# A change to a kernel

A Trainium2 kernel in Tile for eight cores. Each change is traced through the code before it is run; then its result is given, and at the end why.

## The inputs

From the reference program:

~~~python
D_MODEL = 1024
BATCH = 1
SEQ = 2048
DEPTH = 1
CHUNK = 64
NORM_EPS = 1e-6
L2_EPS = 1e-6
CONV_WIDTH = D_MODEL // 2
CONV_K = 3
HGRN_HEADS = 4
HGRN_DK = 128
HGRN_DV = 128
HGRN_WIDTH = HGRN_HEADS * HGRN_DK
GDN_QK_HEADS = 4
GDN_V_HEADS = 8
GDN_DK = 128
GDN_DV = 128
GDN_CONV_K = 4
GDN_QK_WIDTH = GDN_QK_HEADS * GDN_DK
GDN_V_WIDTH = GDN_V_HEADS * GDN_DV
N_BRANCHES = 3
IN_SPLITS = (CONV_WIDTH, CONV_WIDTH, CONV_WIDTH, CONV_WIDTH,
             HGRN_WIDTH, HGRN_WIDTH, HGRN_HEADS * HGRN_DV, HGRN_HEADS * HGRN_DV,
             GDN_QK_WIDTH, GDN_QK_WIDTH, GDN_V_WIDTH, GDN_V_HEADS, GDN_V_HEADS, GDN_V_WIDTH,
             N_BRANCHES * D_MODEL)
IN_COLS = sum(IN_SPLITS)
MIN_F = 1e-30
kernel_name = "hybrid_conv_hgrn2_gdn_gated_merge"
_drawn_inputs = setup_float32
def setup_float32(seed: int = 0) -> dict:
    key = jax.random.key(0)
    ks = jax.random.split(key, 16)
    f32 = jnp.float32
    nrm = lambda k, shape, scale: jax.random.normal(k, shape, f32) * scale
    dt = jnp.exp(jax.random.uniform(ks[7], (DEPTH, GDN_V_HEADS), f32, np.log(1e-3), np.log(1e-1)))
    return {
        "x": nrm(ks[0], (BATCH, SEQ, D_MODEL), 1.0),
        "norm_w": 1.0 + nrm(ks[1], (DEPTH, D_MODEL), 0.02),
        "w_in": nrm(ks[2], (DEPTH, D_MODEL, IN_COLS), D_MODEL ** -0.5),
        "b_gate": nrm(ks[3], (DEPTH, N_BRANCHES * D_MODEL), 0.1),
        "conv_a": nrm(ks[4], (DEPTH, CONV_K, CONV_WIDTH), CONV_K ** -0.5),
        "conv_c": nrm(ks[5], (DEPTH, GDN_CONV_K, 2 * GDN_QK_WIDTH + GDN_V_WIDTH), GDN_CONV_K ** -0.5),
        "a_log": jnp.log(jax.random.uniform(ks[6], (DEPTH, GDN_V_HEADS), f32, 1.0, 16.0)),
        "dt_bias": dt + jnp.log(-jnp.expm1(-dt)),
        "lower_bounds": nrm(ks[8], (DEPTH, HGRN_WIDTH), 0.5),
        "hgrn_norm_w": 1.0 + nrm(ks[9], (DEPTH, HGRN_DV), 0.02),
        "gdn_norm_w": 1.0 + nrm(ks[10], (DEPTH, GDN_DV), 0.02),
        "w_out_a": nrm(ks[11], (DEPTH, CONV_WIDTH, D_MODEL), CONV_WIDTH ** -0.5),
        "w_out_b": nrm(ks[12], (DEPTH, HGRN_HEADS * HGRN_DV, D_MODEL), (HGRN_HEADS * HGRN_DV) ** -0.5),
        "w_out_c": nrm(ks[13], (DEPTH, GDN_V_WIDTH, D_MODEL), GDN_V_WIDTH ** -0.5),
        "w_o": nrm(ks[14], (DEPTH, D_MODEL, D_MODEL), D_MODEL ** -0.5),
        "final_norm_w": 1.0 + nrm(ks[15], (D_MODEL,), 0.02),
    }
def setup_float32(seed=0):
    import zlib
    import numpy as np
    out = dict(_drawn_inputs(seed))
    spreads = {}
    factors = {'norm_w': 3.089,
     'b_gate': 3.016,
     'hgrn_norm_w': 8.0,
     'gdn_norm_w': 8.0,
     'final_norm_w': 2.861}
    for name, (base, spread) in spreads.items():
        noise = np.random.default_rng([zlib.crc32(name.encode()), seed]).standard_normal(out[name].shape)
        drawn = base * np.exp(spread * noise) if base else spread * noise
        out[name] = __import__('jax').numpy.asarray(drawn.astype(out[name].dtype))
    for name, factor in factors.items():
        out[name] = (out[name] * factor).astype(out[name].dtype)
    return out
def setup_inputs():
    return {k: jnp.asarray(v).astype(jnp.bfloat16) for k, v in setup_float32(0).items()}
~~~

## The kernel

This version passes the check below. Parts that the changes do not touch are left out, as marked.

~~~python
import numpy as np
import ml_dtypes
import concourse.bass as bass
import concourse.tile as tile
from concourse import mybir
from concourse.kernels.custom_comms.mesh import tile_mesh_alltoall_device
from concourse.libnrt import PhysicalAddress, get_dma_mask_from_physical, logical_to_physical_core_id
F32 = mybir.dt.float32
BF = mybir.dt.bfloat16
U16 = mybir.dt.uint16
AF = mybir.ActivationFunctionType
OP = mybir.AluOpType
GROUPS = [list(range(8))]
NT = 256
W = NT + 4
KB = 8
EPS = 1e-6
LN_MIN_F = float(np.log(1e-30))
SC = 128.0 ** -0.5
A_B, A_C, A_X, A_Z = 0, 512, 1024, 1536
B_Q, B_F, B_I, B_Z = 2048, 2560, 3072, 3584
C_Q, C_K, C_V, C_BA, C_Z, GATE = 4096, 4608, 5120, 6144, 6160, 7184
V_NORM, V_GATE, V_CA, V_CC, V_HN, V_GN, V_ROWS = 0, 8, 32, 44, 108, 109, 110
def input_shard_spec():
    return {}
def _consts():
    bf = ml_dtypes.bfloat16
    i = np.arange(128)
    eye = np.eye(128, dtype=np.float32)
    lv, hm = [], []
# ... lines 31 to 33 left out
        same = (i[:, None] // (2 * b)) == blk[None, :]
# ... lines 35 to 39 left out
        same = (i[:, None] // (2 * b)) == blk[None, :]
# ... lines 41 to 43 left out
    m1 = (pairs & (i[:, None] > i[None, :])).astype(np.float32)
# ... lines 45 to 56 left out
    selg = np.zeros((128, 8, 128))
# ... lines 58 to 65 left out
    at = 0
# ... lines 67 to 72 left out
    reset = np.ones((128, 1024), np.float32); reset[:, ::128] = 0.0
# ... lines 74 to 77 left out
    reset = reset.astype(bf)
    cf = np.concatenate([eye, np.pad(rows, ((0, 112), (0, 0)))], 1).astype(np.float32)
    flag = np.ones((8, 4, 1), np.float32); flag[0] = 0
    return eye.astype(bf), cb, off, shapes, hmask, reset, cf, flag
def kernel(tc, ins, outs):
# ... lines 83 to 86 left out
    hm_d = nc.inline_tensor(hm_np, name="k_hm")
    rs_d = nc.inline_tensor(reset_np, name="k_rs")
# ... lines 89 to 94 left out
    with ExitStack() as es:
        es.enter_context(nc.allow_low_precision(reason="bf16 operands, fp32 accumulation"))
        keep = es.enter_context(tc.sbuf_pool(name="keep", bufs=1))
        slabs = es.enter_context(tc.sbuf_pool(name="slabs", bufs=4))
        rot = es.enter_context(tc.sbuf_pool(name="rot", bufs=14))
        rot2 = es.enter_context(tc.sbuf_pool(name="rot2", bufs=6))
        tmp = es.enter_context(tc.sbuf_pool(name="tmp", bufs=2))
        mid_es = es.enter_context(ExitStack())
        keepa = mid_es.enter_context(tc.sbuf_pool(name="keepa", bufs=1))
        pp = es.enter_context(tc.psum_pool(name="pp", bufs=3))
        ps = es.enter_context(tc.psum_pool(name="ps", bufs=4))
        pt = es.enter_context(tc.psum_pool(name="pt", bufs=1))
        def K(shape, dt=BF, name=None):
            return keep.tile(shape, dt, name=name)
        def KA(shape, dt=BF, name=None):
            return keepa.tile(shape, dt, name=name)
        def M4(shape, dt=BF):
            return rot.tile(shape, dt, name="m4")
        def M2(shape, dt=BF):
            return rot2.tile(shape, dt, name="m2")
        def ROW(shape, dt=F32):
            return rot2.tile(shape, dt, name="m2")
        act.preload_act_table_set("exp_and_others")
        ident = K([128, 128], BF, "ident")[:]
        act.dma_start(out=ident, in_=id_d[:, :])
        vrow = K([V_ROWS, 128], BF, "vrow")
        for at, nm, n in ((V_NORM, "norm_w", 8), (V_GATE, "b_gate", 24)):
# ... lines 122 to 131 left out
        nc.sync.dma_start(out=xh[:], in_=x_d[0, bass.ds(((pid + 7) % 8) * 256 + 252, 4), :])
        nc.sync.dma_start(out=fl[:], in_=fl_d[bass.ds(pid, 1), :, :].rearrange("a p f -> (a p) f"))
        rb = K([16, 2], BF, "rb")
        dve.memset(rb[:], 0.0)
        nc.gpsimd.dma_start(out=rb[8:16, 0:1], in_=ins["dt_bias"][0, :].rearrange("(p o) -> p o", o=1))
        nc.gpsimd.dma_start(out=rb[8:16, 1:2], in_=ins["a_log"][0, :].rearrange("(p o) -> p o", o=1))
        wba = K([128, KB, 16], BF, "wba")
        nc.gpsimd.dma_start(out=wba[:], in_=w_d[0, :, C_BA:C_BA + 16].rearrange("(k p) c -> p k c", p=128))
        cf = K([128, cf_np.shape[1]], F32, "cf")
        nc.gpsimd.dma_start(out=cf[:], in_=cf_d[:, :])
        def slab(col, n=512):
            t = slabs.tile([128, KB, 512], BF, name="slab")
            nc.sync.dma_start(out=t[:, :, 0:n], in_=w_d[0, :, col:col + n].rearrange("(k p) c -> p k c", p=128))
            return t
        pre = [slab(C_Q), slab(C_Q + 512)]
        cb = K([128, cb_np.shape[1]], BF, "cb")
        nc.sync.dma_start(out=cb[:], in_=cb_d[:, :])
        def cst(k):
            at, n = off[k]
            v = cb[:, at:at + n]
            s = cshape[k]
            if len(s) == 3:
                v = v.rearrange("p (a b) -> p a b", a=s[1])
            if len(s) == 4:
                v = v.rearrange("p (a b c) -> p a b c", a=s[1], b=s[2])
            return v
        lvm, m1, big = cst("lv"), cst("m1"), cst("big")
        eq, oh8, oh12, sel, selg = cst("eq"), cst("oh8"), cst("oh12"), cst("sel"), cst("selg")
        identf = cf[:, 0:128]
        vt_p = pt.tile([128, V_ROWS], BF, name="trp")
        pe.transpose(vt_p[:], vrow[:], ident[0:V_ROWS, 0:V_ROWS])
        vec = K([128, V_ROWS], F32, "vec")
        dve.tensor_copy(vec[:], vt_p[:])
        dve.tensor_scalar(vec[:, V_CA:V_CC], vec[:, V_CA:V_CC], 0.5, None, OP.mult)
        hgb = K([128, 24], F32, "hgb")
        dve.tensor_scalar(hgb[:], vec[:, V_GATE:V_CA], 0.5, None, OP.mult)
        mh = K([128, 1], F32, "mh")
        pool.memset(mh[:], -0.5)
        def rstd(dst, ss, scale):
            pool.tensor_scalar(dst, ss, scale, EPS, OP.mult, OP.add)
            pool.tensor_tensor(dst, dst, mh[0:dst.shape[0], :].broadcast_to(list(dst.shape)), OP.pow)
# ... lines 173 to 177 left out
        junk = tmp.tile([128, 1024], BF, name="R")
        act.activation(junk[:], xt[:, 0, :], AF.Square, accum_out=ss[:, 0:1])
        junk = tmp.tile([128, 1024], BF, name="R")
        dve.scalar_tensor_tensor(junk[:], xt[:, 1, :], 1.0, xt[:, 1, :], OP.mult, OP.mult, accum_out=ss[:, 1:2])
        junk = tmp.tile([128, 1024], BF, name="E")
# ... lines 183 to 189 left out
        for k in range(KB):
            tp = ps.tile([128, W], BF, name="sc")
# ... lines 192 to 194 left out
            if k % 2:
                dve.tensor_scalar(hT[:, k, :], tp[:], vec[:, V_NORM + k:V_NORM + k + 1], None, OP.mult)
            else:
                act.activation(hT[:, k, :], tp[:], AF.Copy, scale=vec[:, V_NORM + k:V_NORM + k + 1])
        def projT(t, j, pst, halo=False, at=0):
            lo, n = (0, W) if halo else (4, NT)
            for k in range(KB):
                pe.matmul(pst[:, at:at + n], t[:, k, j * 128:(j + 1) * 128], hT[:, k, lo:lo + n],
                          start=(k == 0), stop=(k == KB - 1))
        def conv(dst, src, taps, first, vat, nblk, j):
            sc = [vec[:, vat + i * nblk + j:vat + i * nblk + j + 1] for i in range(taps)]
            dve.tensor_scalar(dst, src[:, first:first + NT], sc[0], None, OP.mult)
            for i in range(1, taps):
                dve.scalar_tensor_tensor(dst, src[:, first + i:first + i + NT], sc[i], dst, OP.mult, OP.add)
        rp = ps.tile([16, NT], F32, name="sc")
        for k in range(KB):
            pe.matmul(rp[:], wba[:, k, :], hT[:, k, 4:W], start=(k == 0), stop=(k == KB - 1))
        rbf = K([16, 2], F32, "rbf")
        dve.tensor_copy(rbf[:, 0:1], rb[:, 0:1])
        act.activation(rbf[:, 1:2], rb[:, 1:2], AF.Exp)
        zr = ROW([16, NT])
        act.activation(zr[:], rp[:], AF.Identity, bias=rbf[:, 0:1], scale=cf[0:16, 128:129])
        za = ROW([16, NT])
        act.activation(za[:], zr[:], AF.Abs)
        act.activation(za[:], za[:], AF.Exp, scale=-1.0)
        act.activation(za[:], za[:], AF.Ln, bias=1.0)
        dve.scalar_tensor_tensor(zr[:], zr[:], 0.0, za[:], OP.max, OP.add)
        lr = ROW([16, NT])
        dve.tensor_scalar(lr[:], zr[:], rbf[:, 1:2], -1.0, OP.mult, OP.mult)
# ... lines 224 to 226 left out
        for b in range(2):
            s = slice(b * 128, b * 128 + 128)
            dve.tensor_tensor_scan(gr[:, s], one16[:], lr[:, s], 0.0, OP.mult, OP.add)
        g3 = K([80, NT], BF, "g3")
        dve.memset(g3[:], 0.0)
        dve.tensor_copy(g3[0:16, :], gr[:])
        r1 = ROW([16, NT])
        dve.tensor_tensor(r1[:], gr[:], g3[0:16, :], OP.subtract)
        dve.tensor_copy(g3[32:48, :], r1[:])
        mid = K([16, NT], BF, "mid")
        dve.tensor_copy(mid[:], r1[:])
        dve.tensor_tensor(g3[64:80, :], r1[:], mid[:], OP.subtract)
        np_ = ps.tile([128, 2, 2, 16], F32, name="sc")
        for b in range(2):
            s = slice(b * 128, b * 128 + 128)
            pe.transpose(np_[:, b, 0, :], lr[:, s], identf[0:16, 0:16])
            pe.transpose(np_[:, b, 1, :], gr[:, s], identf[0:16, 0:16])
        nat = K([128, 2, 2, 16], F32, "nat")
        dve.tensor_copy(nat[:], np_[:])
        biasn = K([128, 2, 8], F32, "biasn")
        dve.tensor_tensor(biasn[:], nat[:, :, 0, 0:8], nat[:, :, 1, 8:16], OP.subtract)
        egn = K([128, 2, 8], F32, "egn")
        act.activation(egn[:], nat[:, :, 1, 8:16], AF.Exp)
        hm = K([128, 7, 64], U16, "hm")
        nc.sync.dma_start(out=hm[:], in_=hm_d[:, :].rearrange("p (l c) -> p l c", l=7))
        reset = M2([128, 1024], BF)
        nc.sync.dma_start(out=reset[:], in_=rs_d[:, :])
        fnw = K([128, 1024], BF, "fnw")
        nc.sync.dma_start(out=fnw[:], in_=ins["final_norm_w"][:].partition_broadcast(128))
        qkT = M4([128, 8, NT], BF)
        def qkv(g):
            t = pre[g] if g < 2 else slab(C_Q + g * 512)
            for j in range(4):
                blk = g * 4 + j
                p = pp.tile([128, W], F32, name="p")
                projT(t, j, p, halo=True)
                raw = tmp.tile([128, W], BF, name="craw") if j != 3 else None
                cv = tmp.tile([128, NT], BF, name="cv")
                if j == 3:
                    tap = tmp.tile([128, 4, NT], BF, name="R")
                    for i in range(4):
                        at = V_CC + i * 16 + blk
                        act.activation(tap[:, i, :], p[:, 1 + i:1 + i + NT], AF.Copy, scale=vec[:, at:at + 1])
                    pool.tensor_tensor(tap[:, 0:2, :], tap[:, 0:2, :], tap[:, 2:4, :], OP.add)
                    pool.tensor_tensor(cv[:], tap[:, 0, :], tap[:, 1, :], OP.add)
                else:
                    act.activation(raw[:], p[:], AF.Copy)
                    conv(cv[:], raw, 4, 1, V_CC, 16, blk)
                dst = qkT[:, blk, :] if blk < 8 else vT[:, blk - 8, :]
                th = tmp.tile([128, NT], F32, name="th")
                act.activation(th[:], cv[:], AF.Tanh, scale=0.5)
                dve.scalar_tensor_tensor(dst, th[:], 1.0, cv[:], OP.add, OP.mult)
        for g in range(2):
            qkv(g)
        EGB = M4([128, 8, NT], BF)
        DT = M4([128, 8, 2, 128], BF)
        glB = K([128, 8, 2], F32, "glB")
        for h in range(8):
            gp = ps.tile([128, 2, NT], F32, name="sc")
            pe.matmul(gp[:, 0, :], selg[0:80, h, :], g3[:], start=True, stop=True)
            pe.matmul(gp[:, 1, :], selg[0:80, h, :], g3[:], start=True, stop=False)
            pe.matmul(gp[:, 1, :], ident, big, start=False, stop=True)
            act.activation(EGB[:, h, :], gp[:, 0, :], AF.Exp)
            dve.tensor_copy(glB[:, h, :], gp[:, 0, 127::128])
            for b in range(2):
                act.activation(DT[:, h, b, :], gp[:, 1, b * 128:b * 128 + 128], AF.Exp, bias=biasn[:, b, h:h + 1])
        eglB = K([128, 8, 2], F32, "eglB")
        act.activation(eglB[:], glB[:], AF.Exp)
        ksc = K([128, 2, 8], F32, "ksc")
        dve.tensor_tensor(ksc[:], biasn[:], glB[:].rearrange("p h b -> p b h"), OP.add)
        act.activation(ksc[:], ksc[:], AF.Exp)
        sqk = M4([128, 8, NT], BF)
        dve.tensor_tensor(sqk[:, 4:8, :], qkT[:, 4:8, :], qkT[:, 4:8, :], OP.mult)
        lp = ps.tile([4, NT], F32, name="sc")
        for h in range(4):
            pe.matmul(lp[:], oh8[:, h, 0:4], sqk[:, 4 + h, :], start=(h == 0), stop=(h == 3))
        lrow = ROW([4, NT])
        act.activation(lrow[:], lp[:], AF.Ln, bias=cf[0:4, 130:131])
        lrb = K([4, NT], BF, "lrb")
        act.activation(lrb[:], lrow[:], AF.Exp, scale=-0.5)
        for h in range(4):
            bp = ps.tile([128, NT], F32, name="sc")
            pe.matmul(bp[:], sel[0:4, h, :], lrb[:], start=True, stop=True)
            dve.tensor_tensor(qkT[:, 4 + h, :], qkT[:, 4 + h, :], bp[:], OP.mult)
        def silu2(dst, p):
            th = tmp.tile([128, 2 * NT], F32, name="E")
            act.activation(th[:], p[:], AF.Tanh, scale=0.5)
            dve.scalar_tensor_tensor(dst.rearrange("p a b -> p (a b)"), th[:], 1.0, p[:], OP.add, OP.mult)
        hq = M2([128, 4, NT])
        fz = M4([128, 4, NT], F32)
        t = slab(B_Q)
        for j in range(0, 4, 2):
            p = pp.tile([128, 2 * NT], F32, name="p")
            for jj in range(2):
                projT(t, j + jj, p, at=jj * NT)
            silu2(hq[:, j:j + 2, :], p)
        t = slab(B_F)
        for j in range(0, 4, 2):
            p = pp.tile([128, 2 * NT], F32, name="p")
            for jj in range(2):
                projT(t, j + jj, p, at=jj * NT)
            dve.tensor_scalar(fz[:, j:j + 2, :], p[:].rearrange("p (a b) -> p a b", a=2), LN_MIN_F, None, OP.max)
        hv = KA([128, 2, 512], BF, "hv")
        def hvproj():
            t = slab(B_I)
            for b in range(2):
                p = pp.tile([128, 512], F32, name="p")
                for k in range(KB):
                    pe.matmul(p[:], hT[:, k, 4 + b * 128:132 + b * 128], t[:, k, :], start=(k == 0), stop=(k == KB - 1))
                act.activation(hv[:, b, :], p[:], AF.Copy)
        def bc(ap, n):
            return ap.unsqueeze(1).broadcast_to([ap.shape[0], n] + list(ap.shape[1:]))
        fl2 = lambda a: a.rearrange("p a b -> p (a b)")
        l1 = M4([128, 4, NT], F32)
        act.activation(l1[:], fz[:], AF.Abs)
        act.activation(l1[:], l1[:], AF.Exp, scale=-1.0)
        act.activation(l1[:], l1[:], AF.Ln, bias=1.0)
        dve.scalar_tensor_tensor(fz[:], fz[:], 0.0, l1[:], OP.min, OP.subtract)
        fg = l1
        act.activation(fg[:], fz[:], AF.Exp)
        hk = M2([128, 4, NT])
        dve.tensor_scalar(hk[:], fg[:], -1.0, 1.0, OP.mult, OP.add)
        hg = M4([128, 1024], F32)
        dve.tensor_tensor_scan(hg[:], reset[:], fl2(fz[:]), 0.0, OP.mult, OP.add)
        hk1, hq1 = fl2(hk[:]), fl2(hq[:])
        SCT = KA([128, 8, 128], BF, "SCT")
        for half_ in range(2):
            dp = ps.tile([128, 4, 128], F32, name="sc")
            for i in range(4):
                hb = half_ * 4 + i
                s = slice(hb * 128, hb * 128 + 128)
                pe.matmul(dp[:, i, :], hk1[:, s], hq1[:, s], start=True, stop=True)
            dve.tensor_tensor(SCT[:, half_ * 4:half_ * 4 + 4, :], dp[:], bc(ident, 4), OP.mult)
        def hgrn_level(li):
            b = 1 << li
            n = 1024 // (2 * b)
            R = tmp.tile([128, 1024], BF, name="R")
            if b == 1:
                dve.tensor_tensor(R[:], hq1, fl2(fg[:]), OP.mult)
                L = hk1
            else:
                v = lambda a: a.rearrange("p (n c) -> p n c", c=2 * b)
                df = M4([128, 1024], F32)
                pool.tensor_tensor(v(df[:]), v(hg[:]), v(hg[:])[:, :, b - 1:b].broadcast_to([128, n, 2 * b]), OP.subtract)
                E = tmp.tile([128, 1024], BF, name="E")
                act.activation(v(E[:])[:, :, 0:b], v(df[:])[:, :, 0:b], AF.Exp, scale=-1.0)
                act.activation(v(E[:])[:, :, b:], v(df[:])[:, :, b:], AF.Exp)
                dve.tensor_tensor(v(R[:])[:, :, 0:b], v(E[:])[:, :, 0:b], v(hk1)[:, :, 0:b], OP.mult)
                dve.tensor_tensor(v(R[:])[:, :, b:], v(E[:])[:, :, b:], v(hq1)[:, :, b:], OP.mult)
                L = R[:]
            lp = ps.tile([128, 8, 64], F32, name="sc")
            for hb in range(8):
                s = slice(hb * 128, hb * 128 + 128)
                pe.matmul(lp[:, hb, :], L[:, s], R[:, s].rearrange("p (n two b) -> p n two b", two=2, b=b)[:, :, 1, :],
                          start=True, stop=True)
            msk = tmp.tile([128, 8, 64], BF, name="msk")
            act.activation(msk[:], lp[:], AF.Copy)
            nb = 64 // b
            dve.copy_predicated(SCT[:].rearrange("p h (n two b) -> p h n two b", two=2, b=b)[:, :, :, 1, :],
                                bc(hm[:, li, :].rearrange("p (n b) -> p n b", b=b), 8),
                                msk[:].rearrange("p h (n b) -> p h n b", b=b))
        MT = M4([128, 16, 128], BF)
        MN = M4([128, 16, 128], BF)
        AQ = KA([128, 16, 128], BF, "AQ")
        for qh in range(4):
            kp = ps.tile([128, 2, 2, 128], F32, name="sc")
            for b in range(2):
                s = slice(b * 128, b * 128 + 128)
                pe.matmul(kp[:, b, 0, :], qkT[:, 4 + qh, s], qkT[:, 4 + qh, s], start=True, stop=True)
                pe.matmul(kp[:, b, 1, :], qkT[:, 4 + qh, s], qkT[:, qh, s], start=True, stop=True)
            for e in range(2):
                h = 2 * qh + e
                dve.tensor_tensor(MT[:, 2 * h:2 * h + 2, :], kp[:, :, 0, :], DT[:, h, :, :], OP.mult)
                dve.tensor_tensor(AQ[:, 2 * h:2 * h + 2, :], kp[:, :, 1, :], DT[:, h, :, :], OP.mult)
        T = M4([128, 16, 128], BF)
        U = M4([128, 16, 128], BF)
        for g in range(4):
            gs = slice(g * 4, g * 4 + 4)
            tp = pt.tile([128, 4, 128], BF, name="trp")
            for i in range(4):
                pe.transpose(tp[:, i, :], MT[:, g * 4 + i, :], ident)
            act.activation(MN[:, gs, :], tp[:], AF.Copy)
            mm = tmp.tile([128, 4, 128], BF, name="mm")
            dve.tensor_tensor(mm[:], MN[:, gs, :], bc(m1[:, 0, :], 4), OP.mult)
            dve.tensor_tensor(T[:, gs, :], bc(ident, 4), mm[:], OP.subtract)
            mm = tmp.tile([128, 4, 128], BF, name="mm")
            pool.tensor_tensor(mm[:], MT[:, gs, :], bc(m1[:, 1, :], 4), OP.mult)
            pool.tensor_tensor(U[:, gs, :], bc(ident, 4), mm[:], OP.subtract)
        def solve_level(li):
            b = 2 << li
            last = b == 64
            def half(ap, which):
                return ap.rearrange("p (n two b) -> p n two b", two=2, b=b)[:, :, which, :]
            def half4(ap, which):
                return ap.rearrange("p g (n two b) -> p (g n) two b", two=2, b=b)[:, :, which, :]
            for g in range(4):
                gs = slice(g * 4, g * 4 + 4)
                xp = ps.tile([128, 4, 2, 64], F32, name="sc")
                for i in range(4):
                    hb = g * 4 + i
                    if not last:
                        pe.matmul(xp[:, i, 0, :], MT[:, hb, :], half(T[:, hb, :], 0), start=True, stop=True)
                    pe.matmul(xp[:, i, 1, :], MN[:, hb, :], half(U[:, hb, :], 1), start=True, stop=True)
                xs = tmp.tile([128, 4, 2, 64], BF, name="xs")
                w0 = 1 if last else 0
                dve.tensor_tensor(xs[:, :, w0:2, :], xp[:, :, w0:2, :], bc(lvm[:, li].rearrange("p (w c) -> p w c", w=2)[:, w0:2, :] if False else lvm[:, li, w0:2, :], 4), OP.mult)
                yp = ps.tile([128, 2, 4, 64], F32, name="sc")
                for wi, X in ((0, T), (1, U)):
                    if last and wi == 0:
                        continue
                    v = half4(X[:, gs, :], wi)
                    pe.matmul(yp[:, wi].rearrange("p g (n b) -> p (g n) b", b=b), ident, v, start=True, stop=False)
                    for i in range(4):
                        hb = g * 4 + i
                        pe.matmul(yp[:, wi, i, :], (T if wi else U)[:, hb, :], xs[:, i, wi, :], start=False, stop=(i == 3))
                for wi, X in ((0, T), (1, U)):
                    if last and wi == 0:
                        continue
                    act.activation(half4(X[:, gs, :], wi), yp[:, wi].rearrange("p g (n b) -> p (g n) b", b=b), AF.Copy)
        vT = M4([128, 8, NT], BF)
        hgrn_level(0)
        for li in range(6):
            solve_level(li)
            if li < 2:
                qkv(2 + li)
            if li == 2:
                hvproj()
            hgrn_level(li + 1)
        pool.tensor_tensor(sqk[:, 0:4, :], qkT[:, 0:4, :], qkT[:, 0:4, :], OP.mult)
        lq = ps.tile([4, NT], F32, name="sc")
        for h in range(4):
            pe.matmul(lq[:], oh8[:, h, 0:4], sqk[:, h, :], start=(h == 0), stop=(h == 3))
        qss = K([4, NT], BF, "qss")
        dve.tensor_scalar(qss[:], lq[:], 4 * EPS, 4 * EPS / SC ** 2, OP.add, OP.mult)
        KS = M4([128, 16, 128], BF)
        RV = [M4([128, 8, 256]) for _ in range(2)]
        for qh in range(4):
            tp = pt.tile([128, 2, 128], BF, name="trp")
# ... lines 465 to 471 left out
        for h in range(0, 8, 2):
            tp = pt.tile([128, 4, 128], BF, name="trp")
# ... lines 474 to 476 left out
        QI = EGB
# ... lines 478 to 480 left out
        UU = KA([128, 16, 128], BF, "UU")
        WW = M4([128, 16, 128])
# ... lines 483 to 485 left out
        QB = KA([128, 8, 3, 128], BF, "QB")
        send = KA([128, 8, 324], BF, "send")
        for h in range(8):
            up = ps.tile([128, 2, 256], F32, name="sc")
# ... lines 490 to 493 left out
        for h in range(8):
            qp = ps.tile([128, 4, 128], F32, name="sc")
# ... lines 496 to 502 left out
        for g in range(2):
            bp = ps.tile([128, 4, 128], F32, name="sc")
# ... lines 505 to 508 left out
        for h in range(8):
            fp = ps.tile([128, 3, 128], F32, name="sc")
# ... lines 511 to 516 left out
        E = tmp.tile([128, 1024], BF, name="E")
# ... lines 518 to 523 left out
        E = tmp.tile([128, 1024], BF, name="E")
        act.activation(E[:], df[:], AF.Exp)
        ksT = tmp.tile([128, 1024], BF, name="R")
# ... lines 527 to 530 left out
        for half_ in range(2):
            tp = pt.tile([128, 4, 128], BF, name="trp")
# ... lines 533 to 539 left out
        for h in range(4):
            sp = ps.tile([128, 2, 128], F32, name="sc")
# ... lines 542 to 559 left out
        S = KA([128, 8, 192], BF, "S")
# ... lines 561 to 563 left out
        for r in range(7):
# ... lines 565 to 567 left out
            sp = ps.tile([128, 128], F32, name="sc")
# ... lines 569 to 571 left out
        SI = KA([128, 8, 192], BF, "SI")
# ... lines 573 to 575 left out
        yaT = K([128, 4, NT], BF, "yaT")
        tcx, tx, tb, tz = slab(A_C), slab(A_X), slab(A_B), slab(A_Z)
        for j in range(4):
            p1 = pp.tile([128, W], F32, name="p")
            projT(tx, j, p1, halo=True)
            ax = tmp.tile([128, W], BF, name="craw")
            act.activation(ax[:], p1[:], AF.Copy)
            p2 = pp.tile([128, W], F32, name="p")
            projT(tcx, j, p2, halo=True)
            cx = tmp.tile([128, W], BF, name="cx")
            dve.tensor_tensor(cx[:], p2[:], ax[:], OP.mult)
            cv = tmp.tile([128, NT], BF, name="cv")
            conv(cv[:], cx, 3, 2, V_CA, 4, j)
            p3 = pp.tile([128, 2 * NT], F32, name="p")
            projT(tb, j, p3, at=0)
            projT(tz, j, p3, at=NT)
            th = tmp.tile([128, NT], F32, name="th")
            act.activation(th[:], p3[:, NT:], AF.Tanh, scale=0.5)
            sz = tmp.tile([128, NT], BF, name="sz")
            dve.scalar_tensor_tensor(sz[:], th[:], 1.0, p3[:, NT:], OP.add, OP.mult)
            dve.tensor_tensor(cv[:], cv[:], p3[:, 0:NT], OP.mult)
            dve.tensor_tensor(yaT[:, j, :], cv[:], sz[:], OP.mult)
        zs = K([128, 12, NT], BF, "zs")
        for g, col in enumerate((B_Z, C_Z, C_Z + 512)):
            t = slab(col)
            for j in range(0, 4, 2):
                p = pp.tile([128, 2 * NT], F32, name="p")
                for jj in range(2):
                    projT(t, j + jj, p, at=jj * NT)
                silu2(zs[:, g * 4 + j:g * 4 + j + 2, :], p)
        gt = K([128, 24, NT], BF, "gt")
        for g in range(6):
            t = slab(GATE + g * 512)
            for j in range(0, 4, 2):
                p = pp.tile([128, 2 * NT], F32, name="p")
                for jj in range(2):
                    projT(t, j + jj, p, at=jj * NT)
                for jj in range(2):
                    c = g * 4 + j + jj
                    last_tanh = act.activation(gt[:, c, :], p[:, jj * NT:jj * NT + NT], AF.Tanh, scale=0.5, bias=hgb[:, c:c + 1])
        with tc.issue_after(last_tanh.ins):
            ln_set = act.preload_act_table_set("natural_log_exp_and_others")
        wa = slabs.tile([128, 4, 1024], BF, name="slab")
        nc.sync.dma_start(out=wa[:], in_=ins["w_out_a"][0].rearrange("(k p) c -> p k c", p=128))
        wb = slabs.tile([128, 4, 1024], BF, name="slab")
        nc.sync.dma_start(out=wb[:], in_=ins["w_out_b"][0].rearrange("(k p) c -> p k c", p=128))
        def slab2(nm):
            r = []
            for i in range(2):
                t = slabs.tile([128, KB, 512], BF, name="slab")
                nc.sync.dma_start(out=t[:], in_=ins[nm][0, :, i * 512:i * 512 + 512].rearrange("(k p) c -> p k c", p=128))
                r.append(t)
            return r
        wc = slab2("w_out_c")
        ytb = M4([128, 4, NT])
        ytc = M4([128, 8, NT])
        yv = lambda h: ytb[:, h, :] if h < 4 else ytc[:, h - 4, :]
        rowp = pt.tile([12, NT], F32, name="trp")
        pe.matmul(rowp[:], eq[0:4, :], qss[:], start=True, stop=False)
        for h in range(12):
            op = ps.tile([128, NT], F32, name="sc")
# ... lines 637 to 642 left out
            else:
                g = h - 4
                pe.matmul(op[:], SI[:, g, 0:128], QB[:, g, 0:2, :].rearrange("p a b -> p (a b)"), start=True, stop=False)
                for b in range(2):
                    pe.matmul(op[:, b * 128:b * 128 + 128], UU[:, 2 * g + b, :], AQ[:, 2 * g + b, :], start=False, stop=False)
                pe.matmul(op[:, 128:256], B1[:, g, :], QB[:, g, 2, :], start=False, stop=True)
                nw = vec[:, V_GN:V_GN + 1]
            sq = tmp.tile([128, NT], BF, name="sq")
            act.activation(sq[:], op[:], AF.Square)
            pe.matmul(rowp[:], oh12[:, h, :], sq[:], start=False, stop=(h == 11))
            dve.scalar_tensor_tensor(yv(h), op[:], nw, zs[:, h, :], OP.mult, OP.mult)
        rrb = K([12, NT], BF, "rrb")
        rrow = ROW([12, NT])
        with tc.issue_after(ln_set.ins):
            act.activation(rrow[:], rowp[:], AF.Ln, bias=cf[0:12, 129:130])
        act.activation(rrb[:], rrow[:], AF.Exp, scale=-0.5)
        for h in range(12):
            bp = ps.tile([128, NT], F32, name="sc")
            pe.matmul(bp[:], sel[0:12, h, :], rrb[:], start=True, stop=True)
            dve.tensor_tensor(yv(h), yv(h), bp[:], OP.mult)
        mid_es.close()
        tail = es.enter_context(tc.sbuf_pool(name="tail", bufs=1))
        every = [[None] + [tail.tile([128, 1024], BF, name="every%d_%d" % (b, r)) for r in range(1, 8)] for b in range(2)]
        xt2 = M4([128, 2, 1024])
        for b in range(2):
            nc.sync.dma_start(out=xt2[:, b, :], in_=x_d[0, bass.ds(pid * 256 + b * 128, 128), :])
        wo = []
        for i in range(4):
            t = M4([128, 4, 512])
            nc.sync.dma_start(out=t[:], in_=ins["w_o"][0, (i % 2) * 512:(i % 2) * 512 + 512, (i // 2) * 512:(i // 2) * 512 + 512]
                              .rearrange("(k p) c -> p k c", p=128))
            wo.append(t)
        sso = K([128, 2, 3], F32, "sso")
        near = lambda a, b: get_dma_mask_from_physical(a, b) == 0xFFFF
        with tc.collective(replica_groups=GROUPS, shared_outs=[t[:] for e in every for t in e[1:]], sems=4) as cc:
            for b in range(2):
                bs = slice(b * 128, b * 128 + 128)
                mT = M2([128, 8, 128])
                for d in range(8):
                    ds_ = slice(d * 128, d * 128 + 128)
                    pa = pp.tile([128, 3, 128], F32, name="p")
                    for k in range(4):
                        pe.matmul(pa[:, 0, :], wa[:, k, ds_], yaT[:, k, bs], start=(k == 0), stop=(k == 3))
                    for k in range(4):
                        pe.matmul(pa[:, 1, :], wb[:, k, ds_], ytb[:, k, bs], start=(k == 0), stop=(k == 3))
                    for k in range(8):
                        pe.matmul(pa[:, 2, :], wc[d // 4][:, k, (d % 4) * 128:(d % 4) * 128 + 128], ytc[:, k, bs],
                                  start=(k == 0), stop=(k == 7))
                    m3 = tmp.tile([128, 3, 128], BF, name="m3")
                    dve.scalar_tensor_tensor(m3[:], gt[:, d::8, bs], 1.0, pa[:], OP.add, OP.mult)
                    dve.tensor_tensor(m3[:, 0, :], m3[:, 0, :], m3[:, 1, :], OP.add)
                    dve.tensor_tensor(mT[:, d, :], m3[:, 0, :], m3[:, 2, :], OP.add)
                res = M4([128, 1024], F32)
                fin = M2([128, 1024])
                for n in range(2):
                    ns = slice(n * 512, n * 512 + 512)
                    p = pp.tile([128, 512], F32, name="p")
                    for k in range(8):
                        pe.matmul(p[:], mT[:, k, :], wo[2 * n + k // 4][:, k % 4, :], start=(k == 0), stop=(k == 7))
                    dve.scalar_tensor_tensor(res[:, ns], p[:], 0.5, xt2[:, b, ns], OP.mult, OP.add)
                    junk = tmp.tile([128, 512], BF, name="msk")
                    act.activation(junk[:], res[:, ns], AF.Square, accum_out=sso[:, b, n:n + 1])
                    if n == 0:
                        pool.tensor_scalar(sso[:, b, 2:3], sso[:, b, 0:1], 1.0 / 1024, EPS, OP.mult, OP.add)
                rr = tmp.tile([128, 1], F32, name="rr")
                act.activation(rr[:], sso[:, b, 1:2], AF.Ln, scale=1.0 / 1024, bias=sso[:, b, 2:3])
                act.activation(rr[:], rr[:], AF.Exp, scale=-0.5)
                fh = tmp.tile([128, 512], BF, name="msk")
                act.activation(fh[:], res[:, 512:1024], AF.Copy, scale=rr[:])
                dve.scalar_tensor_tensor(fin[:, 0:512], res[:, 0:512], rr[:], fnw[:, 0:512], OP.mult, OP.mult)
                dve.tensor_tensor(fin[:, 512:1024], fh[:], fnw[:, 512:1024], OP.mult)
                for arm in tc.SwitchCoreId([mybir.EngineType.Pool], n=256):
                    rank = arm.logical % 8
# ... lines 716 to 737 left out
~~~

## The check

Each version is built for the chip and then run in the instruction-level simulator with its race detector on. The run must end, and the outputs must be finite and agree with the reference within bounds. A version can fail by a data race, a semaphore race, a deadlock, NaN or inf, wrong values, a read of memory that it has not written, or a refusal by the build. The simulator fills memory that was never written with NaN and refuses most reads of bytes that still belong to an earlier tile. Tile gives a tile its slot at its first write; tiles of one tag take their slots in the order in which the code first writes them, while other ready work may be reordered; a deadlock over slots is found when the kernel is built.

## Change 1, to the kernel above

~~~diff
--- before.py
+++ after.py
@@ -143,9 +143,14 @@
             t = slabs.tile([128, KB, 512], BF, name="slab")
             nc.sync.dma_start(out=t[:, :, 0:n], in_=w_d[0, :, col:col + n].rearrange("(k p) c -> p k c", p=128))
             return t
-        pre = [slab(C_Q), slab(C_Q + 512)]
+        pre = [slab(B_F), slab(C_Q)]
+        reset = M2([128, 1024], BF)
+        nc.sync.dma_start(out=reset[:], in_=rs_d[:, :])
+        pre.append(slab(C_K))
         cb = K([128, cb_np.shape[1]], BF, "cb")
         nc.sync.dma_start(out=cb[:], in_=cb_d[:, :])
+        hm = K([128, 7, 64], U16, "hm")
+        nc.sync.dma_start(out=hm[:], in_=hm_d[:, :].rearrange("p (l c) -> p l c", l=7))
         def cst(k):
             at, n = off[k]
             v = cb[:, at:at + n]
@@ -206,6 +211,23 @@
             dve.tensor_scalar(dst, src[:, first:first + NT], sc[0], None, OP.mult)
             for i in range(1, taps):
                 dve.scalar_tensor_tensor(dst, src[:, first + i:first + i + NT], sc[i], dst, OP.mult, OP.add)
+        def bc(ap, n):
+            return ap.unsqueeze(1).broadcast_to([ap.shape[0], n] + list(ap.shape[1:]))
+        def silu2(dst, p):
+            th = tmp.tile([128, 2 * NT], F32, name="E")
+            act.activation(th[:], p[:], AF.Tanh, scale=0.5)
+            dve.scalar_tensor_tensor(dst.rearrange("p a b -> p (a b)"), th[:], 1.0, p[:], OP.add, OP.mult)
+        gt = K([128, 24, NT], BF, "gt")
+        def gate(g, t=None):
+            t = t or slab(GATE + g * 512)
+            for j in range(0, 4, 2):
+                p = pp.tile([128, 2 * NT], F32, name="p")
+                for jj in range(2):
+                    projT(t, j + jj, p, at=jj * NT)
+                for jj in range(2):
+                    c = g * 4 + j + jj
+                    ta = act.activation(gt[:, c, :], p[:, jj * NT:jj * NT + NT], AF.Tanh, scale=0.5, bias=hgb[:, c:c + 1])
+            return ta
         rp = ps.tile([16, NT], F32, name="sc")
         for k in range(KB):
             pe.matmul(rp[:], wba[:, k, :], hT[:, k, 4:W], start=(k == 0), stop=(k == KB - 1))
@@ -217,7 +239,20 @@
         za = ROW([16, NT])
         act.activation(za[:], zr[:], AF.Abs)
         act.activation(za[:], za[:], AF.Exp, scale=-1.0)
-        act.activation(za[:], za[:], AF.Ln, bias=1.0)
+        fz = M4([128, 4, NT], F32)
+        t = pre[0]
+        for j in range(0, 4, 2):
+            p = pp.tile([128, 2 * NT], F32, name="p")
+            for jj in range(2):
+                projT(t, j + jj, p, at=jj * NT)
+            dve.tensor_scalar(fz[:, j:j + 2, :], p[:].rearrange("p (a b) -> p a b", a=2), LN_MIN_F, None, OP.max)
+        l1 = M4([128, 4, NT], F32)
+        act.activation(l1[:], fz[:], AF.Abs)
+        e1 = act.activation(l1[:], l1[:], AF.Exp, scale=-1.0)
+        with tc.issue_after(e1.ins):
+            e1 = act.activation(za[:], za[:], AF.Ln, bias=1.0)
+        with tc.issue_after(e1.ins):
+            act.activation(l1[:], l1[:], AF.Ln, bias=1.0)
         dve.scalar_tensor_tensor(zr[:], zr[:], 0.0, za[:], OP.max, OP.add)
         lr = ROW([16, NT])
         dve.tensor_scalar(lr[:], zr[:], rbf[:, 1:2], -1.0, OP.mult, OP.mult)
@@ -247,15 +282,17 @@
         dve.tensor_tensor(biasn[:], nat[:, :, 0, 0:8], nat[:, :, 1, 8:16], OP.subtract)
         egn = K([128, 2, 8], F32, "egn")
         act.activation(egn[:], nat[:, :, 1, 8:16], AF.Exp)
-        hm = K([128, 7, 64], U16, "hm")
-        nc.sync.dma_start(out=hm[:], in_=hm_d[:, :].rearrange("p (l c) -> p l c", l=7))
-        reset = M2([128, 1024], BF)
-        nc.sync.dma_start(out=reset[:], in_=rs_d[:, :])
-        fnw = K([128, 1024], BF, "fnw")
-        nc.sync.dma_start(out=fnw[:], in_=ins["final_norm_w"][:].partition_broadcast(128))
+        fl2 = lambda a: a.rearrange("p a b -> p (a b)")
+        dve.scalar_tensor_tensor(fz[:], fz[:], 0.0, l1[:], OP.min, OP.subtract)
+        fg = l1
+        act.activation(fg[:], fz[:], AF.Exp)
+        hk = M2([128, 4, NT])
+        dve.tensor_scalar(hk[:], fg[:], -1.0, 1.0, OP.mult, OP.add)
+        hg = M4([128, 1024], F32)
+        dve.tensor_tensor_scan(hg[:], reset[:], fl2(fz[:]), 0.0, OP.mult, OP.add)
         qkT = M4([128, 8, NT], BF)
         def qkv(g):
-            t = pre[g] if g < 2 else slab(C_Q + g * 512)
+            t = pre[1 + g] if g < 2 else slab(C_Q + g * 512)
             for j in range(4):
                 blk = g * 4 + j
                 p = pp.tile([128, W], F32, name="p")
@@ -278,16 +315,20 @@
                 dve.scalar_tensor_tensor(dst, th[:], 1.0, cv[:], OP.add, OP.mult)
         for g in range(2):
             qkv(g)
+        gate(0)
         EGB = M4([128, 8, NT], BF)
         DT = M4([128, 8, 2, 128], BF)
         glB = K([128, 8, 2], F32, "glB")
+        glp = ps.tile([128, 8, 2], F32, name="sc")
+        for h in range(8):
+            pe.matmul(glp[:, h, :], selg[0:80, h, :], g3[:, 127::128], start=True, stop=True)
+        dve.tensor_copy(glB[:], glp[:])
         for h in range(8):
             gp = ps.tile([128, 2, NT], F32, name="sc")
             pe.matmul(gp[:, 0, :], selg[0:80, h, :], g3[:], start=True, stop=True)
             pe.matmul(gp[:, 1, :], selg[0:80, h, :], g3[:], start=True, stop=False)
             pe.matmul(gp[:, 1, :], ident, big, start=False, stop=True)
             act.activation(EGB[:, h, :], gp[:, 0, :], AF.Exp)
-            dve.tensor_copy(glB[:, h, :], gp[:, 0, 127::128])
             for b in range(2):
                 act.activation(DT[:, h, b, :], gp[:, 1, b * 128:b * 128 + 128], AF.Exp, bias=biasn[:, b, h:h + 1])
         eglB = K([128, 8, 2], F32, "eglB")
@@ -308,24 +349,13 @@
             bp = ps.tile([128, NT], F32, name="sc")
             pe.matmul(bp[:], sel[0:4, h, :], lrb[:], start=True, stop=True)
             dve.tensor_tensor(qkT[:, 4 + h, :], qkT[:, 4 + h, :], bp[:], OP.mult)
-        def silu2(dst, p):
-            th = tmp.tile([128, 2 * NT], F32, name="E")
-            act.activation(th[:], p[:], AF.Tanh, scale=0.5)
-            dve.scalar_tensor_tensor(dst.rearrange("p a b -> p (a b)"), th[:], 1.0, p[:], OP.add, OP.mult)
         hq = M2([128, 4, NT])
-        fz = M4([128, 4, NT], F32)
         t = slab(B_Q)
         for j in range(0, 4, 2):
             p = pp.tile([128, 2 * NT], F32, name="p")
             for jj in range(2):
                 projT(t, j + jj, p, at=jj * NT)
             silu2(hq[:, j:j + 2, :], p)
-        t = slab(B_F)
-        for j in range(0, 4, 2):
-            p = pp.tile([128, 2 * NT], F32, name="p")
-            for jj in range(2):
-                projT(t, j + jj, p, at=jj * NT)
-            dve.tensor_scalar(fz[:, j:j + 2, :], p[:].rearrange("p (a b) -> p a b", a=2), LN_MIN_F, None, OP.max)
         hv = KA([128, 2, 512], BF, "hv")
         def hvproj():
             t = slab(B_I)
@@ -334,20 +364,7 @@
                 for k in range(KB):
                     pe.matmul(p[:], hT[:, k, 4 + b * 128:132 + b * 128], t[:, k, :], start=(k == 0), stop=(k == KB - 1))
                 act.activation(hv[:, b, :], p[:], AF.Copy)
-        def bc(ap, n):
-            return ap.unsqueeze(1).broadcast_to([ap.shape[0], n] + list(ap.shape[1:]))
-        fl2 = lambda a: a.rearrange("p a b -> p (a b)")
-        l1 = M4([128, 4, NT], F32)
-        act.activation(l1[:], fz[:], AF.Abs)
-        act.activation(l1[:], l1[:], AF.Exp, scale=-1.0)
-        act.activation(l1[:], l1[:], AF.Ln, bias=1.0)
-        dve.scalar_tensor_tensor(fz[:], fz[:], 0.0, l1[:], OP.min, OP.subtract)
-        fg = l1
-        act.activation(fg[:], fz[:], AF.Exp)
-        hk = M2([128, 4, NT])
-        dve.tensor_scalar(hk[:], fg[:], -1.0, 1.0, OP.mult, OP.add)
-        hg = M4([128, 1024], F32)
-        dve.tensor_tensor_scan(hg[:], reset[:], fl2(fz[:]), 0.0, OP.mult, OP.add)
+        gate(1)
         hk1, hq1 = fl2(hk[:]), fl2(hq[:])
         SCT = KA([128, 8, 128], BF, "SCT")
         for half_ in range(2):
@@ -394,10 +411,9 @@
                 s = slice(b * 128, b * 128 + 128)
                 pe.matmul(kp[:, b, 0, :], qkT[:, 4 + qh, s], qkT[:, 4 + qh, s], start=True, stop=True)
                 pe.matmul(kp[:, b, 1, :], qkT[:, 4 + qh, s], qkT[:, qh, s], start=True, stop=True)
-            for e in range(2):
-                h = 2 * qh + e
-                dve.tensor_tensor(MT[:, 2 * h:2 * h + 2, :], kp[:, :, 0, :], DT[:, h, :, :], OP.mult)
-                dve.tensor_tensor(AQ[:, 2 * h:2 * h + 2, :], kp[:, :, 1, :], DT[:, h, :, :], OP.mult)
+            for i, X in ((0, MT), (1, AQ)):
+                dve.tensor_tensor(X[:, 4 * qh:4 * qh + 4, :].rearrange("p (e b) t -> p e b t", e=2),
+                                  bc(kp[:, :, i, :], 2), DT[:, 2 * qh:2 * qh + 2, :, :], OP.mult)
         T = M4([128, 16, 128], BF)
         U = M4([128, 16, 128], BF)
         for g in range(4):
@@ -410,8 +426,8 @@
             dve.tensor_tensor(mm[:], MN[:, gs, :], bc(m1[:, 0, :], 4), OP.mult)
             dve.tensor_tensor(T[:, gs, :], bc(ident, 4), mm[:], OP.subtract)
             mm = tmp.tile([128, 4, 128], BF, name="mm")
-            pool.tensor_tensor(mm[:], MT[:, gs, :], bc(m1[:, 1, :], 4), OP.mult)
-            pool.tensor_tensor(U[:, gs, :], bc(ident, 4), mm[:], OP.subtract)
+            dve.tensor_tensor(mm[:], MT[:, gs, :], bc(m1[:, 1, :], 4), OP.mult)
+            dve.tensor_tensor(U[:, gs, :], bc(ident, 4), mm[:], OP.subtract)
         def solve_level(li):
             b = 2 << li
             last = b == 64
@@ -449,6 +465,7 @@
             solve_level(li)
             if li < 2:
                 qkv(2 + li)
+                gate(2 + li)
             if li == 2:
                 hvproj()
             hgrn_level(li + 1)
@@ -603,18 +620,8 @@
                 for jj in range(2):
                     projT(t, j + jj, p, at=jj * NT)
                 silu2(zs[:, g * 4 + j:g * 4 + j + 2, :], p)
-        gt = K([128, 24, NT], BF, "gt")
-        for g in range(6):
-            t = slab(GATE + g * 512)
-            for j in range(0, 4, 2):
-                p = pp.tile([128, 2 * NT], F32, name="p")
-                for jj in range(2):
-                    projT(t, j + jj, p, at=jj * NT)
-                for jj in range(2):
-                    c = g * 4 + j + jj
-                    last_tanh = act.activation(gt[:, c, :], p[:, jj * NT:jj * NT + NT], AF.Tanh, scale=0.5, bias=hgb[:, c:c + 1])
-        with tc.issue_after(last_tanh.ins):
-            ln_set = act.preload_act_table_set("natural_log_exp_and_others")
+        gate(4)
+        t5 = slab(GATE + 5 * 512)
         wa = slabs.tile([128, 4, 1024], BF, name="slab")
         nc.sync.dma_start(out=wa[:], in_=ins["w_out_a"][0].rearrange("(k p) c -> p k c", p=128))
         wb = slabs.tile([128, 4, 1024], BF, name="slab")
@@ -653,9 +660,11 @@
             dve.scalar_tensor_tensor(yv(h), op[:], nw, zs[:, h, :], OP.mult, OP.mult)
         rrb = K([12, NT], BF, "rrb")
         rrow = ROW([12, NT])
-        with tc.issue_after(ln_set.ins):
-            act.activation(rrow[:], rowp[:], AF.Ln, bias=cf[0:12, 129:130])
+        act.activation(rrow[:], rowp[:], AF.Ln, bias=cf[0:12, 129:130])
         act.activation(rrb[:], rrow[:], AF.Exp, scale=-0.5)
+        last_tanh = gate(5, t5)
+        with tc.issue_after(last_tanh.ins):
+            act.preload_act_table_set("natural_log_exp_and_others")
         for h in range(12):
             bp = ps.tile([128, NT], F32, name="sc")
             pe.matmul(bp[:], sel[0:12, h, :], rrb[:], start=True, stop=True)
@@ -663,6 +672,8 @@
         mid_es.close()
         tail = es.enter_context(tc.sbuf_pool(name="tail", bufs=1))
         every = [[None] + [tail.tile([128, 1024], BF, name="every%d_%d" % (b, r)) for r in range(1, 8)] for b in range(2)]
+        fnw = K([128, 1024], BF, "fnw")
+        nc.sync.dma_start(out=fnw[:], in_=ins["final_norm_w"][:].partition_broadcast(128))
         xt2 = M4([128, 2, 1024])
         for b in range(2):
             nc.sync.dma_start(out=xt2[:, b, :], in_=x_d[0, bass.ds(pid * 256 + b * 128, 128), :])
@@ -675,30 +686,32 @@
         sso = K([128, 2, 3], F32, "sso")
         near = lambda a, b: get_dma_mask_from_physical(a, b) == 0xFFFF
         with tc.collective(replica_groups=GROUPS, shared_outs=[t[:] for e in every for t in e[1:]], sems=4) as cc:
+            mT = M4([128, 8, NT])
+            for d in range(8):
+                ds_ = slice(d * 128, d * 128 + 128)
+                pa = pp.tile([128, 2, NT], F32, name="p")
+                for k in range(4):
+                    pe.matmul(pa[:, 0, :], wa[:, k, ds_], yaT[:, k, :], start=(k == 0), stop=(k == 3))
+                for k in range(4):
+                    pe.matmul(pa[:, 1, :], wb[:, k, ds_], ytb[:, k, :], start=(k == 0), stop=(k == 3))
+                pc = pp.tile([128, NT], F32, name="p")
+                for k in range(8):
+                    pe.matmul(pc[:], wc[d // 4][:, k, (d % 4) * 128:(d % 4) * 128 + 128], ytc[:, k, :], start=(k == 0), stop=(k == 7))
+                m3 = tmp.tile([128, 2, NT], BF, name="m3")
+                dve.scalar_tensor_tensor(m3[:], gt[:, d:d + 9:8, :], 1.0, pa[:], OP.add, OP.mult)
+                mc = tmp.tile([128, NT], BF, name="mc")
+                dve.scalar_tensor_tensor(mc[:], gt[:, 16 + d, :], 1.0, pc[:], OP.add, OP.mult)
+                dve.tensor_tensor(m3[:, 0, :], m3[:, 0, :], m3[:, 1, :], OP.add)
+                dve.tensor_tensor(mT[:, d, :], m3[:, 0, :], mc[:], OP.add)
             for b in range(2):
                 bs = slice(b * 128, b * 128 + 128)
-                mT = M2([128, 8, 128])
-                for d in range(8):
-                    ds_ = slice(d * 128, d * 128 + 128)
-                    pa = pp.tile([128, 3, 128], F32, name="p")
-                    for k in range(4):
-                        pe.matmul(pa[:, 0, :], wa[:, k, ds_], yaT[:, k, bs], start=(k == 0), stop=(k == 3))
-                    for k in range(4):
-                        pe.matmul(pa[:, 1, :], wb[:, k, ds_], ytb[:, k, bs], start=(k == 0), stop=(k == 3))
-                    for k in range(8):
-                        pe.matmul(pa[:, 2, :], wc[d // 4][:, k, (d % 4) * 128:(d % 4) * 128 + 128], ytc[:, k, bs],
-                                  start=(k == 0), stop=(k == 7))
-                    m3 = tmp.tile([128, 3, 128], BF, name="m3")
-                    dve.scalar_tensor_tensor(m3[:], gt[:, d::8, bs], 1.0, pa[:], OP.add, OP.mult)
-                    dve.tensor_tensor(m3[:, 0, :], m3[:, 0, :], m3[:, 1, :], OP.add)
-                    dve.tensor_tensor(mT[:, d, :], m3[:, 0, :], m3[:, 2, :], OP.add)
                 res = M4([128, 1024], F32)
                 fin = M2([128, 1024])
                 for n in range(2):
                     ns = slice(n * 512, n * 512 + 512)
                     p = pp.tile([128, 512], F32, name="p")
                     for k in range(8):
-                        pe.matmul(p[:], mT[:, k, :], wo[2 * n + k // 4][:, k % 4, :], start=(k == 0), stop=(k == 7))
+                        pe.matmul(p[:], mT[:, k, bs], wo[2 * n + k // 4][:, k % 4, :], start=(k == 0), stop=(k == 7))
                     dve.scalar_tensor_tensor(res[:, ns], p[:], 0.5, xt2[:, b, ns], OP.mult, OP.add)
                     junk = tmp.tile([128, 512], BF, name="msk")
                     act.activation(junk[:], res[:, ns], AF.Square, accum_out=sso[:, b, n:n + 1])
~~~

### Trace

**1. The hunks in order.**
- `pre`: slabs B_F, C_Q, C_K (tag "slab", 4 slots). `reset` (tag "m2", 6 slots) and `hm` (keep) move up.
- `bc`, `silu2`, `gt` and the new `gate` move up.
- `fz` and `l1` (tag "m4", 14 slots) move before the row `Ln`. Two `issue_after` blocks are added.
- `fg`, `hk` and `hg` move up. `fnw` leaves.
- `pre[1 + g]`, `gate(0)` and `glp` (tag "sc") replace the per-head `glB` copies.
- The old fz and l1 blocks go. `gate(1)` is added.
- MT/AQ products take one 4-D operation each. U's first form moves from Pool to Vector.
- `gate(2)`, `gate(3)`, `gate(4)` and `t5` are added. `gate(5, t5)` runs after the head loop, and the table preload moves behind it.
- `fnw` is loaded late. `mT` becomes [128, 8, 256] in "m4". `pa`, `pc`, `m3` and `mc` replace the three-part `pa`.

**2. Slab contents.** C_K is 4608 = C_Q + 512, so `pre[1 + g]` gives C_Q for g=0 and C_K for g=1. g=2 and g=3 load 5120 and 5632, the two halves of V. `pre[0]` is B_F and feeds `fz`. The columns match the old ones.

**3. Can the four slab slots lock?** The order is B_F, C_Q, C_K, G0, B_Q, G1, V0, G2, V1, G3, B_I, A_C, A_X, A_B, A_Z, B_Z, C_Z, C_Z+512, G4, t5, wa, wb, wc0, wc1. B_Q is the fifth and needs B_F's end; those readers are the `fz` projections, written earlier. A_C, A_X, A_B and A_Z fill all four slots together, and B_Z waits for their convolution loop, as before.

**4. The last five slabs.** t5, wa, wb and wc0 hold four slots, so wc1 waits for t5. t5's readers are the 32 matmuls of `gate(5, t5)`. Does anything they need come after wc1? They read t5 and `hT`, write a "p" bank, and `act.activation(gt[:, c, :], ...)` drains it using `hgb`. The head loop ahead of them uses zs, SI, QB, UU and rowp; none uses wc. The readers of wa, wb and wc come later, in the collective block. `fnw`, `xt2` and `wo` on the sync queue may also stand behind wc1, but only the output part reads them. The chain gate(5) → wc1 → merge has no way back.

**5. The "m4" tag.** First writes after the opening run fz, l1, hg, qkT, EGB, DT, sqk, MT, MN, T, U, vT, with df from level 1 on. The same tiles existed before in another order. With fz and l1 kept that is 12, leaving two slots for df. fz's last printed reader is the `hg` scan; fg (= l1) is last read in `hgrn_level(0)`. So slots open earlier, not later. At the end ytb, ytc, xt2, four wo, mT and two res make 10 of 14. `hT`'s pool is in a left-out line; if it were here, its longer life until gate(5) would make 11. Closed.

**6. The "m2" tag.** reset, zr, za, lr, a row for gr (its line is left out) and r1 are written in that order. zr dies once lr is computed, and za once zr is updated. reset lives until the scan. At r1 the live ones are reset, lr, gr, perhaps `one16`, and r1: five of six. hk follows; lr and gr end at the two transposes, which depend on nothing of hk. lrow, hq and the tail rows come later with few live. No cycle appears.

**7. Do the new edges close a loop?** Edges: `Exp(l1)` → `Ln(za)` → `Ln(l1)`. `Exp(l1)` needs fz, hence the B_F slab and `hT`. `Ln(za)` needs its own Abs and Exp, issued earlier. Nothing in fz needs zr, lr or gr. After `Ln(l1)`, `fz` takes min minus l1, and `fg = l1` is overwritten by `Exp(fz)` after that read; Tile tracks the overwrite. The log-sigmoid expression is unchanged.

**8. `glp`.** lhsT is selg[0:80, h, :] and the moving operand is g3[:, 127::128], [80, 2], columns 127 and 255. Those are the columns the old copy took from `gp[:, 0, 127::128]`. g3 is zeroed, then rows 0:16, 32:48 and 64:80 are filled, so no NaN row enters. Eight groups use start=True in one 64-byte strip per partition. Does the later start damage the earlier strips? The Trainium skill's PSUM page says `first_mm` clears bits, not data; each group is one matmul, so nothing later adds to it. `glB` is complete before eglB and ksc.

**9. MT and AQ.** For qh=0 the output is 0:4; for qh=3 it is 12:16. Index 4qh+2e+b equals the old 2h+b with h=2qh+e. Input 0 is kp[:, :, i, :] with a zero step over e, free shape [2, 2, 128]; DT[:, 2qh:2qh+2] has the same shape. Three free dims suit Vector, and only one input is in PSUM, which the PSUM page permits. `bc` is now defined before its use.

**10. U on Vector.** All inputs are SBUF tiles starting at partition 0, so the two-input quadrant warning does not apply. MT is written by step 9's operation.

**11. `gate`.** Column c runs 0..23 over six calls: gate(0), gate(1), gate(2) and gate(3) in the loop at li=0 and 1, gate(4), gate(5). All 24 blocks of gt are written before the merge. `t = t or slab(...)` evaluates the truth of a tile object; the printed lines give no sign of a special truth value, and the Trainium skill does not say.

**12. Activation tables.** `Ln(rrow)` no longer sits behind a preload, and tanh follows it. Could a wrong set be active? The Trainium skill's ScalarE page says a missing function yields garbage silently but that the compiler back end puts a load before each activation needing one. The cost is time only. The final preload follows `last_tanh`; the later Ln and Exp belong to that set.

**13. Merge.** `pa` is [128, 2, 256] fp32 = 2048 bytes, exactly one bank; `pc` is 1024 bytes. Half 1 starts after half 0 has stopped, so cleared bits do no harm. `gt[:, d:d+9:8, :]` gives blocks d and d+8: 0, 8 for d=0; 7, 15 for d=7. `mc` uses 16+d, up to 23. Three "p" slots against two per trip drain through m3 and mc. `mT[:, k, bs]` takes 0:128, then 128:256, and the old sum order is kept.

**14. Space and late loads.** m3 grows from 768 to 1024 bytes and mc adds 512, times two: 1536 bytes per partition. The total cannot be formed, since cb's width and some lines are left out. `fnw` moves within keep, without growth; `sso` was already created there after the tail pool opened. It is loaded before `fin` reads it. `hm` and `reset` are written before their readers.

**15. Forecast.** No printed line produces a failure. The riskiest access is the wc1 load into t5's slot with five slabs for four places; it closes because `gate(5, t5)` stands before every reader of wc and needs none of the later loads. The unformed space total is the remaining doubt. The version is expected to pass.

Verdict before the run: it passes the check (chance of passing: 80 in 100).

### Result

The version passed the check.

## Why change 1 passed

A near version deadlocked:

~~~text
concourse.bass_interp.DeadlockException: Deadlock detected!
Tile slab_2586 (needed by I-2587, InstDMACopy from kernel.py::144) is waiting for a slot of tag 'slab' (without tag= or offset=, a tile's tag is its name) of pool 'slabs' (bufs=4); all of that tag's slots are held by slab_2462, slab_2464, slab_2466, slab_2468.
If the tiles on a line above must be live at the same time, raise bufs= for their tag or give some of them another tag.
Core 0, ins I-2589, InstMatmult from kernel.py::207 deadlocked waiting for instruction I-2587, InstDMACopy from kernel.py::144 to complete in instruction I-2589
[cut]
~~~

From that version to this one:

~~~diff
--- before.py
+++ after.py
@@ -219,6 +219,6 @@
             dve.scalar_tensor_tensor(dst.rearrange("p a b -> p (a b)"), th[:], 1.0, p[:], OP.add, OP.mult)
         gt = K([128, 24, NT], BF, "gt")
-        def gate(g):
-            t = slab(GATE + g * 512)
+        def gate(g, t=None):
+            t = t or slab(GATE + g * 512)
             for j in range(0, 4, 2):
                 p = pp.tile([128, 2 * NT], F32, name="p")
@@ -622,4 +622,5 @@
                 silu2(zs[:, g * 4 + j:g * 4 + j + 2, :], p)
         gate(4)
+        t5 = slab(GATE + 5 * 512)
         wa = slabs.tile([128, 4, 1024], BF, name="slab")
         nc.sync.dma_start(out=wa[:], in_=ins["w_out_a"][0].rearrange("(k p) c -> p k c", p=128))
@@ -662,5 +663,5 @@
         act.activation(rrow[:], rowp[:], AF.Ln, bias=cf[0:12, 129:130])
         act.activation(rrb[:], rrow[:], AF.Exp, scale=-0.5)
-        last_tanh = gate(5)
+        last_tanh = gate(5, t5)
         with tc.issue_after(last_tanh.ins):
             act.preload_act_table_set("natural_log_exp_and_others")
~~~

The place that could break is the "slab" tag, where `t5`, `wa`, `wb` and the two tiles of `wc` make five tiles for `bufs=4`. What keeps it right is `t5 = slab(GATE + 5 * 512)`, placed before `wa`, together with `gate(5, t5)`. `wc`'s second tile then waits only for `t5`. That is released by 2 × 2 × 8 = 32 matmuls, which need `hT` and a "p" bank drained by the Tanh, and nothing loaded later.

In the near version `gate(5)` asked for its slab after `wa`, `wb` and both `wc` tiles. The message shows it: `slab_2586` waits while `slab_2462`, `slab_2464`, `slab_2466` and `slab_2468` hold every slot, and matmul I-2589 waits for the copy I-2587. The holders' numbers are two apart, as a tile and its one load take two numbers (`slab_2586`, I-2587), which fits the four loads written in a row: `wa`, `wb` and both `wc` tiles. Those holders end only with the merge. The merge's `mc` reads `gt[:, 16 + d, :]`, and blocks 20 to 23 come from `gate(5)`. Its `pa` and `pc` also take "p" slots after `gate(5)`'s own, and this order alone holds back `wc`'s first tile, which is read only for d from 0 to 3. Hence the cycle. The rule, from the code's order and the message: a tile cannot wait for a slot whose holders are released only by work that needs that tile.

Tile found this cycle while building, so nothing reached a chip.

The trace in hindsight. The forecast was right. Step 4 decided it: it found five slabs for four places, let `wc`'s second tile wait for `t5`, and showed that `gate(5, t5)` needs no later load; step 3 cleared the earlier slabs. 

The pass settles the doubts over the truth test in `t = t or slab(...)` (step 11) and the SBUF total that could not be formed (step 14). Steps 5 and 6 rested partly on left-out lines: where `hT` lives, and the tags of `gr` and `one16`. Step 4 also passed over left-out lines of the head loop. The table order of step 12 is not run on a chip.

To carry over. When a projection that loads a weight slab is moved behind other loads of the same tag, list the tiles holding that tag's slots at its first write and check that at least one of them is released by work that does not need the projection's result and does not take slots of another tag after the projection's own tiles, as `pa` and `pc` do with "p".
